# A change to a kernel

A Trainium2 kernel in raw Bass for eight cores. Each change is traced through the code before it is run; then its result is given, and at the end why.

## The inputs

From the reference program:

~~~python
D_MODEL = 1024
BATCH = 8
SEQ = 4096
DEPTH = 2
D_MIX = D_MODEL
D_A = D_MIX // 2
D_B = D_MIX - D_A
CHUNK = 128
H_A = 4
HD_A = D_A // H_A
H_B = 4
HD_B = D_B // H_B
CONV_W = 31
D_FF = 4 * D_MODEL
IN_COLS = 2 * D_A + 2 * D_B
EPS = 1e-6
def setup_inputs(seed: int = 0) -> dict:
    key = jax.random.key(seed)
    ks = jax.random.split(key, 20)
    f32 = jnp.float32
    nrm = lambda k, shape, scale: jax.random.normal(k, shape, f32) * scale
    return {
        "x": jax.random.normal(ks[0], (BATCH, SEQ, D_MODEL), f32),
        "norm1_g": 1.0 + nrm(ks[1], (DEPTH, D_MODEL), 0.05),
        "w_in": nrm(ks[2], (DEPTH, D_MODEL, IN_COLS), D_MODEL ** -0.5),
        "sgu_ln_g": 1.0 + nrm(ks[3], (DEPTH, D_A), 0.05),
        "sgu_ln_b": nrm(ks[4], (DEPTH, D_A), 0.02),
        "sgu_w": nrm(ks[5], (DEPTH, H_A, CHUNK, CHUNK), CHUNK ** -0.5),
        "sgu_b": 1.0 + nrm(ks[6], (DEPTH, H_A, CHUNK), 0.1),
        "conv_w": nrm(ks[7], (DEPTH, CONV_W, D_B), CONV_W ** -0.5),
        "conv_b": nrm(ks[8], (DEPTH, D_B), 0.02),
        "conv_ln_g": 1.0 + nrm(ks[9], (DEPTH, D_B), 0.05),
        "conv_ln_b": nrm(ks[10], (DEPTH, D_B), 0.02),
        "w_out": nrm(ks[11], (DEPTH, D_MIX, D_MODEL), D_MIX ** -0.5),
        "norm2_g": 1.0 + nrm(ks[12], (DEPTH, D_MODEL), 0.05),
        "w_ff1": nrm(ks[13], (DEPTH, D_MODEL, D_FF), D_MODEL ** -0.5),
        "w_ff2": nrm(ks[14], (DEPTH, D_FF, D_MODEL), D_FF ** -0.5),
        "final_g": 1.0 + nrm(ks[15], (D_MODEL,), 0.05),
    }
~~~

## The kernel

This version passes the check below. Parts that the changes do not touch are left out, as marked.

~~~python
import numpy as np
from contextlib import ExitStack
import concourse.bass as bass
import concourse.mybir as mybir
from concourse.bass_utils import run_bass_kernel_spmd
F32 = mybir.dt.float32
BF16 = mybir.dt.bfloat16
AF = mybir.ActivationFunctionType
ALU = mybir.AluOpType
AX = mybir.AxisListType
D = 1024
T = 4096
TB = 1024
# ... lines 14 to 17 left out
KW = 31
PH = 4
NM = TB // PH
NQ = (KW - 1 + PH - 1) // PH + 1
HALO = NQ - 1
NS = NQ * PH
O_G1, O_G2, O_GF, O_SLG, O_SLB, O_CB, O_CG, O_CBE = 0, 16, 32, 40, 48, 56, 88, 120
NPV = 152
T_WS, T_BIAS, T_TAP = 0, 1024, 2048
NPT = 2048 + 32 * NS
LI = 2
SLOTS = 8
FILLS = [("wi", 2), ("wi", 3), ("wi", 1), ("wi", 0)] + [("tap", g) for g in range(4)] + [("wo", 0), ("wo", 1)]
for _q in range(4):
    FILLS += [("w1", _q, 0), ("w1", _q, 1), ("w2", _q, 0), ("w2", _q, 1)]
NFILL = len(FILLS)
FILL_NO = {f: k for k, f in enumerate(FILLS)}
def slot_of(i, *fill):
    return (i * NFILL + FILL_NO[fill]) % SLOTS
def done_with(i, fill):
    kind = fill[0]
# ... lines 39 to 47 left out
def slot_before(i, *fill):
    n = i * NFILL + FILL_NO[fill] - SLOTS
    return done_with(n // NFILL, FILLS[n % NFILL]) if n >= 0 else None
# ... lines 51 to 60 left out
class Counts:
# ... lines 62 to 64 left out
    def sem(self, kind):
        if kind not in self.handle:
            self.handle[kind] = self.stack.enter_context(self.nc.semaphore("s_" + kind))
        return self.handle[kind]
    def tick(self, kind, *key, by=1):
        self.value[kind] = self.value.get(kind, 0) + by
        self.now[(kind,) + key] = self.value[kind]
        return self.sem(kind), by
    def dma(self, kind, *key):
        return self.tick(kind, *key, by=16)
class Waits:
    def __init__(self, engine, counts):
        self.engine, self.counts, self.seen = engine, counts, {}
    def wait_ge(self, kind, *key):
        v = self.counts.known.get((kind,) + key)
        if v is None:
            assert not self.counts.known, (kind,) + key
            return
        if self.seen.get(kind, 0) < v:
            self.engine.wait_ge(self.counts.sem(kind), v)
            self.seen[kind] = v
def build_once(known):
    nc = bass.Bass("TRN2", target_bir_lowering=False)
    xT = nc.dram_tensor("xT", [D, T], F32, kind="ExternalInput").ap()
    w_in = nc.dram_tensor("w_in", [2 * D, 2048], F32, kind="ExternalInput").ap()
    w_out = nc.dram_tensor("w_out", [2 * D, D], F32, kind="ExternalInput").ap()
    w_ff1 = nc.dram_tensor("w_ff1", [2 * D, DFF], F32, kind="ExternalInput").ap()
    w_ff2 = nc.dram_tensor("w_ff2", [2 * DFF, D], F32, kind="ExternalInput").ap()
    pv_d = nc.dram_tensor("pv", [128, NPV], F32, kind="ExternalInput").ap()
# ... lines 94 to 101 stand in the diff
        return st.enter_context(nc.sbuf_tensor(name, shape, dt))
    X = sb("X", [128, 8, TB], F32)
    H = sb("H", [128, 8, TB], BF16)
    MIX = sb("MIX", [128, 8, TB], BF16)
    U = sb("U", [128, 4, TB], BF16)
    VN = sb("VN", [128, 8, 512], BF16)
    Fb = sb("F", [128, 2, 8, 512], BF16)
    GP = sb("GP", [128, 4, PH, HALO + NM], BF16)
    TAIL = sb("TAIL", [128, 2, 4, PH, HALO], BF16)
    SIG = sb("SIG", [128, 2, 512], F32)
    RT = sb("RT", [128, 2, 512], F32)
    SQ = sb("SQ", [128, 2, 1024], BF16)
    CS = sb("CS", [128, 2, NM], BF16)
    NSD = sb("NSD", [128, 2, 512], F32)
    W = sb("W", [128, SLOTS, 8, 512], BF16)
    TP8 = sb("TP8", [128, 32, 128], BF16)
    NSF = sb("NSF", [128, 512], F32)
    PV = sb("PV", [128, NPV], F32)
    TAPS = sb("TAPS", [128, 32, NS], BF16)
    MASK = sb("MASK", [128, 32], BF16)
# ... lines 122 to 127 stand in the diff
    CBC = sb("CBC", [128, 32], F32)
    ST = sb("ST", [128, 8, 6], F32)
    MV = sb("MV", [128, 8, 2], F32)
    SDV = sb("SDV", [128, 8], F32)
    RV = sb("RV", [128, 8], F32)
    EPSC = sb("EPSC", [128, 1], F32)
    PSA = st.enter_context(nc.psum_tensor("ps", [128, 4096], F32))
    def bank(b, n=1):
        return PSA[:, b * 512:(b + n) * 512]
    F_f32 = Fb[:].rearrange("p a b c -> p (a b c)").bitcast(F32)
    MIX_f32 = MIX[:].rearrange("p a b -> p (a b)").bitcast(F32)
    X2 = U[:].rearrange("p a b -> p (a b)").rearrange("p (t c) -> p t c", c=512)
    SIGf = SIG[:].rearrange("p a b -> p (a b)")
    NSDf = NSD[:].rearrange("p a b -> p (a b)")
    PT = F_f32[:, 0:NPT]
    NJF = F_f32[:, NPT:NPT + 128]
    def gv(tc):
        return F_f32[:, tc * 512:(tc + 1) * 512]
    def cc_buf(gi):
# ... lines 147 to 154 stand in the diff
        return PV[:, off + i: off + i + 1]
    def xs(dc, tt):
        return X[:, dc, tsl(tt)]
    def ms(dc, tt):
        return MIX_f32[:, dc * 512:(dc + 1) * 512]
    def sqbuf(name, dc):
        return X2[:, dc, :] if name == "u" else VN[:, dc, :]
    def tapflat(slot):
        return W[:, slot, :, :].rearrange("p a b -> p (a b)")
    def mean_ap(gi):
        return RT[:, gi // 2, (gi % 2) * NM:(gi % 2 + 1) * NM]
    relu_slots = [SIG[:, 0, :], SIG[:, 1, :], RT[:, 0, :], RT[:, 1, :]]
    NL = LI * NB
    def place(i):
        return i // LI, i % LI
    def is_last(i):
        return i % LI == LI - 1
    def has_more(i):
        return is_last(i) and i + 1 < NL
    def carry_of(i):
        if i == 0:
            return [("sq1", 8), ("ss1", 1), ("h1", 8)]
        if i % LI:
# ... lines 178 to 181 left out
    def tensor_program():
        pe, on = nc.tensor, Waits(nc.tensor, C)
# ... lines 184 to 191 left out
        def claim(b, *by):
            if b in emptied:
                on.wait_ge(*emptied[b])
            emptied[b] = by
        def weights_in(i, *fill):
            if i == 0 and fill[0] == "wi" and fill[1] >= 2:
                return
            if fill[0] == "tap":
                if i >= LI:
                    on.wait_ge("tapld%d" % fill[1], i)
                return
            on.wait_ge("w%d" % slot_of(i, *fill), i, fill)
# ... lines 204 to 210 left out
        def gated(i, tt, gi):
# ... lines 212 to 216 left out
            if i == 0:
                on.wait_ge("wq%d" % gi, i, 2)
            for dc in range(8):
                on.wait_ge("h", i, "n1", tt, dc)
# ... lines 221 to 224 left out
            if i == 0:
                on.wait_ge("wq%d" % gi, i, 3)
# ... lines 227 to 231 left out
        def v_mm(i, tc):
# ... lines 233 to 237 left out
            for dc in range(8):
                on.wait_ge("h", i, "n1", tc // 4, dc)
# ... lines 240 to 242 left out
        def u_mm(i, cc, tt):
# ... lines 244 to 251 left out
            mm.then_inc(*C.tick("u", i, cc, tt))
        def conv_mm(i, gi):
# ... lines 254 to 256 left out
            on.wait_ge("spread%d" % gi, i)
# ... lines 258 to 279 left out
        def conv_var(i, pair):
            b = next_bank()
            claim(b, "cln", i, pair)
            var_bank[(i, pair)] = b
            for k in range(2):
                on.wait_ge("csq", i, 2 * pair + k)
                for a in range(PH):
                    mm = pe.matmul(bank(b)[:, k * NM:(k + 1) * NM], lhsT=ONESJ[:],
                                   rhs=SQ[:, k, a * NM:(a + 1) * NM], start=(a == 0), stop=(a == PH - 1))
            mm.then_inc(*C.tick("var", i, pair))
        def sgu_mm(i, h, cg):
            l = i % LI
            b = next_bank()
            claim(b, "sgu1", i, h, cg)
            sgu_bank[(i, h, cg)] = b
            for k in range(4):
                tc = cg * 4 + k
                on.wait_ge("vn", i, tc)
                mm = pe.matmul(bank(b)[:, k * 128:(k + 1) * 128], lhsT=VN[:, tc, h * 128:(h + 1) * 128],
                               rhs=WM[:, l * 4 + h, :], start=True, stop=True)
            mm.then_inc(*C.tick("sgu", i, h, cg))
        def wout_mm(i, tt, dco, b, kcs):
            s = slot_of(i, "wo", dco // 4)
            weights_in(i, "wo", dco // 4)
            for kc in kcs:
                if kc < 4:
                    on.wait_ge("sgu2", i, kc, tt)
                else:
                    on.wait_ge("gather%d" % (kc - 4), i)
                mm = pe.matmul(bank(b), lhsT=W[:, s, kc, (dco % 4) * 128:(dco % 4 + 1) * 128], rhs=mixv(kc, tt),
                               start=(kc == 0), stop=(kc == 7))
            if kcs[-1] == 7:
                mm.then_inc(*C.tick("wout", i, tt, dco))
                wout_bank[(i, tt, dco)] = b
        def wout_whole(i, tt, dco):
            b = next_bank()
            claim(b, "xo", i, tt, dco)
            wout_mm(i, tt, dco, b, range(8))
        def ff1_mm(i, q, tt, hc):
            s = slot_of(i, "w1", q, hc // 4)
            weights_in(i, "w1", q, hc // 4)
            b = next_bank()
            claim(b, "f", i, q, tt, hc)
            ff1_bank[(i, q, tt, hc)] = b
            for dc in range(8):
                on.wait_ge("h", i, "n2", tt, dc)
                mm = pe.matmul(bank(b), lhsT=W[:, s, dc, (hc % 4) * 128:(hc % 4 + 1) * 128], rhs=H[:, dc, tsl(tt)],
                               start=(dc == 0), stop=(dc == 7))
            mm.then_inc(*C.tick("ff1", i, q, tt, hc))
        def ff2_mm(i, q, tt, dco):
            s = slot_of(i, "w2", q, dco // 4)
            weights_in(i, "w2", q, dco // 4)
            b = next_bank()
            claim(b, "xf", i, q, tt, dco)
            ff2_bank[(i, q, tt, dco)] = b
            for hc in range(8):
                on.wait_ge("f", i, q, tt, hc)
# ... lines 337 to 342 stand in the diff
            more, last = has_more(i), is_last(i)
            set_banks([0, 1, 2, 3, 4, 5])
            carry = expand(carry_of(i))
            fol = following(4, len(carry))
            for gi in range(4):
                gated(i, 0, gi)
                for k in fol[gi]:
                    if carry[k][0] == "ss1":
                        norm_sum(i, "n1", 1, "u")
                    if carry[k][0] == "fs":
                        norm_sum(i - 1, "nf", 1, "v")
            for gi in range(4):
# ... lines 355 to 360 stand in the diff
                for hf in range(2):
                    claim(4 - hf, "add")
                    pe.matmul(bank(4 - hf), lhsT=ONESB[:], rhs=WM[:, hf * 4:hf * 4 + 4, :].rearrange("p a t -> p (a t)"),
                              start=True, stop=True).then_inc(*C.tick("wsum", hf))
            set_banks([0, 1, 2, 3])
            if i < LI:
                on.wait_ge("jones")
# ... lines 368 to 376 left out
            conv_var(i, 0)
            conv_mean(i, 2)
            conv_mm(i, 3)
            set_banks([0, 1, 2, 3, 4, 5])
            v_mm(i, 4)
            v_mm(i, 5)
            conv_mean(i, 3)
# ... lines 384 to 391 stand in the diff
            for h in range(4):
                sgu_mm(i, h, 0)
            for cc in range(4):
                u_mm(i, cc, 1)
            for h in range(4):
# ... lines 397 to 399 left out
            for dco in range(6):
                b = next_bank()
                claim(b, "xo", i, 0, dco)
# ... lines 403 to 412 left out
            for q in range(3):
# ... lines 414 to 419 left out
                pre = expand([("sq", 8), ("ss", 1)]) if more and q == 2 else []
                fol = following(16, len(pre))
                for k in range(16):
                    ff2_mm(i, q, k // 8, k % 8)
                    for j in fol[k]:
                        if pre[j][0] == "ss":
                            norm_sum(i + 1, "n1", 0, "u")
# ... lines 427 to 448 left out
    def scalar_program():
        act, on = nc.scalar, Waits(nc.scalar, C)
        def square(i, n, tt, dc, src, buf):
            if src is ms:
                on.wait_ge("xm%d" % dc, i, tt)
            elif i == 0 and n == "n1":
# ... lines 455 to 459 left out
            if dc == 0:
# ... lines 461 to 465 left out
                else:
                    if n == "n2":
                        on.wait_ge("sgu2", i, 3, 1)
                    elif i > 0:
                        on.wait_ge("ss", *((i - 1, "n2", 1) if tt == 0 else (i, "n1", 0)))
                    elif tt == 1:
                        on.wait_ge("ss", i, "n1", 0)
            act.activation(out=sqbuf(buf, dc), in_=src(dc, tt), func=AF.Square).then_inc(*C.tick("sq", i, n, tt, dc))
        def rstd(i, n, tt, ns, free=None):
# ... lines 475 to 478 left out
            act.activation(out=ns, in_=bank(6 + tt), func=AF.Ln, bias=EPSC[:], scale=1.0 / D).then_inc(*C.tick("ln", i, n, tt))
            on.wait_ge("ln", i, n, tt)
            act.activation(out=ns, in_=ns, func=AF.Exp, scale=-0.5).then_inc(*C.tick("rstd", i, n, tt))
        def rstd1(i, tt):
            rstd(i, "n1", tt, NSD[:, tt, :], ("h", i - 1, "n2", tt, 7) if i else None)
        def rstdf(i, tt):
            free = ("fin", i, 0, 7) if tt else (("fin", i - LI, 1, 7) if i >= LI else None)
            rstd(i, "nf", tt, NSF[:], free)
        def tanh(i, tt, gi):
            on.wait_ge("proj", i, tt, gi)
            if tt == 0 and gi < 2 and i > 0:
# ... lines 490 to 497 stand in the diff
                on.wait_ge("add")
                on.wait_ge("wm")
                on.wait_ge("tapcast")
            elif tc == 0:
                on.wait_ge("ff2", i - 1, 3, 1, 7)
            act.activation(out=gv(tc), in_=bank(v_bank.get((i, tc), 0)), func=AF.Gelu).then_inc(*C.tick("gv", i, tc))
        def u_gelu(i, cc, tt):
            on.wait_ge("u", i, cc, tt)
            if cc == 0:
                on.wait_ge("ss", i, "n1", 1)
            act.activation(out=U[:, cc, tsl(tt)], in_=bank(u_bank.get((i, cc, tt), 0)),
                           func=AF.Gelu).then_inc(*C.tick("ug", i, cc, tt))
        def conv_mean(i, gi):
# ... lines 511 to 513 left out
            act.activation(out=mean_ap(gi), in_=bank(m_bank.get((i, gi), 0))[:, 0:NM],
# ... lines 515 to 522 left out
        def ln_pair(i, p):
# ... lines 524 to 526 left out
            act.activation(out=RT[:, p, :], in_=bank(var_bank.get((i, p), 0)), func=AF.Ln, bias=EPSC[:],
                           scale=1.0 / 128.0).then_inc(*C.tick("cln", i, p))
            ts = slice(4 * p, 4 * p + 4)
            on.wait_ge("vstat", i, 4 * p + 3)
            act.activation(out=SDV[:, ts], in_=MV[:, ts, 1], func=AF.Ln, bias=EPSC[:],
                           scale=1.0).then_inc(*C.tick("vln", i, p))
            on.wait_ge("cln", i, p)
            act.activation(out=RT[:, p, :], in_=RT[:, p, :], func=AF.Exp, scale=-0.5).then_inc(*C.tick("crstd", i, p))
# ... lines 535 to 537 left out
            act.activation(out=RV[:, ts], in_=SDV[:, ts], func=AF.Exp, scale=-0.5).then_inc(*C.tick("vrstd", i, p))
        def silu(i, gi):
            l = i % LI
            on.wait_ge("cnorm", i, gi)
            on.wait_ge("tail", i, gi)
            cc = cc_buf(gi)
# ... lines 544 to 548 left out
        def relu(i, q, tt, hc):
# ... lines 550 to 558 left out
            act.activation(out=relu_slots[k % 4], in_=bank(ff1_bank.get((i, q, tt, hc), 0)),
# ... lines 560 to 563 left out
        for dc in range(8):
            square(0, "n1", 0, dc, xs, "u")
        rstd1(0, 0)
        for i in range(NL):
            more, last = has_more(i), is_last(i)
            carry = expand(carry_of(i))
            fol = following(4, len(carry))
            for gi in range(4):
                tanh(i, 0, gi)
                for k in fol[gi]:
                    what, dc = carry[k]
                    if what == "sq1":
                        square(i, "n1", 1, dc, xs, "u")
# ... lines 577 to 580 left out
            for gi in range(4):
                tanh(i, 1, gi)
# ... lines 583 to 593 left out
            silu(i, 0)
            silu(i, 1)
            conv_mean(i, 3)
            v_gelu(i, 4)
            v_gelu(i, 5)
# ... lines 599 to 609 stand in the diff
                square(i, "n2", 0, dco, xs, "v")
            square(i, "n2", 1, 0, xs, "u")
            n2_rstd(i, 0)
            for dco in range(1, 8):
                square(i, "n2", 1, dco, xs, "u")
            for q in range(3):
# ... lines 616 to 621 left out
                if more and q == 2:
                    for dc in range(8):
                        square(i + 1, "n1", 0, dc, ms, "u")
                    rstd(i + 1, "n1", 0, NSD[:, 0, :], ("h", i, "n2", 0, 7))
            for hc in range(8):
                relu(i, 3, 0, hc)
            for dco in range(8):
                if last:
                    square(i, "nf", 0, dco, xs, "v")
                else:
                    square(i + 1, "n1", 0, dco, xs, "u")
            side = side_of(i)
            fol = following(8, len(side))
            for hc in range(8):
                relu(i, 3, 1, hc)
                for j in fol[hc]:
# ... lines 638 to 640 left out
                    elif what == "sq1":
                        square(i + 1, "n1", 1, dc, ms, "u")
# ... lines 643 to 646 left out
            for dco in range(8):
                if last:
                    square(i, "nf", 1, dco, xs, "v")
                else:
                    square(i + 1, "n1", 1, dco, xs, "u")
        rstdf(NL - 1, 1)
    def vector_program():
        dve, on = nc.vector, Waits(nc.vector, C)
        def norm_h(i, n, tt, dc, src):
            l = i % LI
            on.wait_ge("pv", 0)
            on.wait_ge("rstd", i, n, tt)
            if n == "n2":
                on.wait_ge("u", i, 3, tt)
            elif i > 0:
                on.wait_ge("ff1", i - 1, 3, tt, 7)
# ... lines 663 to 671 stand in the diff
            on.wait_ge("rstd", i, "nf", tt)
            on.wait_ge("sq", i, "nf", tt, dc)
            on.wait_ge("xf", i, 3, tt, dc)
            dve.scalar_tensor_tensor(out=xs(dc, tt), in0=xs(dc, tt), scalar=pvc(O_GF, dc), in1=NSF[:], op0=ALU.mult,
                                     op1=ALU.mult).then_inc(*C.tick("fin", i, tt, dc))
        def final_step(i, tt, k):
            if k % 5 < 4:
                final_x(i, tt, (k // 5) * 4 + k % 5)
        def gate(i, tt, gi):
            on.wait_ge("tanh", i, tt, gi)
            if i and not is_last(i):
# ... lines 683 to 712 stand in the diff
                              axis=AX.X).then_inc(*C.tick("cbs"))
        def late_consts():
            on.wait_ge("cbm")
            dve.tensor_tensor(out=CBC[:].rearrange("p (g a) -> p g a", a=PH),
                              in0=PV[:, O_CB:O_CB + 32].rearrange("p (g a) -> p g a", a=PH),
                              in1=bank(5)[:, 0:8].unsqueeze(2).to_broadcast([128, 8, PH]),
                              op=ALU.add).then_inc(*C.tick("cbc"))
            on.wait_ge("wsum", 1)
            for lh in range(8):
                o = dve.scalar_tensor_tensor(out=ADD[:, lh, :], in0=bank(4 - lh // 4)[:, (lh % 4) * 128:(lh % 4 + 1) * 128],
                                             scalar=pvc(O_SLB, lh), in1=PT[:, T_BIAS + lh * 128:T_BIAS + (lh + 1) * 128],
                                             op0=ALU.mult, op1=ALU.add)
            o.then_inc(*C.tick("add"))
        def conv_red(i, gi):
            l, b0 = i % LI, 4 + 2 * (gi % 2)
# ... lines 728 to 732 left out
            dve.tensor_reduce(out=CS[:, gi % 2, :], in_=bank(b0, 2).rearrange("p (a m) -> p m a", a=PH), op=ALU.add,
                              axis=AX.X).then_inc(*C.tick("csum", i, gi))
            dve.tensor_copy(out=TAIL[:, l, gi], in_=GP[:, gi, :, NM:NM + HALO]).then_inc(*C.tick("tail", i, gi))
        def conv_evac(i, gi):
            l, b0 = i % LI, 4 + 2 * (gi % 2)
# ... lines 738 to 740 left out
            elif gi == 0:
                on.wait_ge("wout", i - 1, 1, 7)
                if not is_last(i):
                    on.wait_ge("h", i, "n1", 1, 7)
            if gi == 2:
                on.wait_ge("glu", i, 1, 3)
            if gi == 3:
                on.wait_ge("h", i, "n1", 1, 7)
            cc = cc_buf(gi)
            for a in range(PH):
                k = (l * 4 + gi) * 4 + a
                e = dve.scalar_tensor_tensor(out=cc[:, a * NM:(a + 1) * NM],
                                             in0=bank(b0 + a // 2)[:, (a % 2) * NM:(a % 2 + 1) * NM],
                                             scalar=CBC[:, k:k + 1], in1=mean_ap(gi), op0=ALU.add, op1=ALU.add)
            e.then_inc(*C.tick("evac", i, gi))
        def conv_norm(i, gi):
            on.wait_ge("crstd", i, gi // 2)
            on.wait_ge("csq", i, gi)
            c3 = cc_buf(gi).rearrange("p (a m) -> p a m", a=PH)
            rs = mean_ap(gi).unsqueeze(1).to_broadcast([128, PH, NM])
            dve.tensor_tensor(out=c3, in0=c3, in1=rs, op=ALU.mult).then_inc(*C.tick("cnorm", i, gi))
# ... lines 762 to 768 left out
        def v_norm(i, tc):
# ... lines 770 to 774 left out
            dve.tensor_scalar(out=VN[:, tc, :], in0=gv(tc), scalar1=MV[:, tc, 0:1], scalar2=RV[:, tc:tc + 1],
                              op0=ALU.subtract, op1=ALU.mult).then_inc(*C.tick("vn", i, tc))
        def sgu(i, h, cg):
            l = i % LI
            k = (cg * 4 + h) % 2
            on.wait_ge("sgu", i, h, cg)
            on.wait_ge("add")
            on.wait_ge("var", i, 1)
            if cg * 4 + h >= 2:
                p = cg * 4 + h - 2
                on.wait_ge("sgu2", i, p % 4, p // 4)
            tmp = SQ[:, k, 0:512]
            dve.scalar_tensor_tensor(out=tmp.rearrange("p (i t) -> p i t", i=4),
                                     in0=bank(sgu_bank.get((i, h, cg), 0)).rearrange("p (i t) -> p i t", i=4),
                                     scalar=pvc(O_SLG, l * 4 + h),
                                     in1=ADD[:, l * 4 + h, :].unsqueeze(1).to_broadcast([128, 4, 128]),
                                     op0=ALU.mult, op1=ALU.add).then_inc(*C.tick("sgu1", i, h, cg))
# ... lines 792 to 798 stand in the diff
            if i % LI == 0:
# ... lines 800 to 806 stand in the diff
            if q:
                on.wait_ge("ff2", i, q - 1, tt, 7)
            else:
                on.wait_ge("vn", i, 7)
            dve.tensor_tensor(out=Fb[:, tt, hc, :], in0=bank(ff1_bank.get((i, q, tt, hc), 0)),
                              in1=relu_slots[(q * 16 + tt * 8 + hc) % 4], op=ALU.mult).then_inc(*C.tick("f", i, q, tt, hc))
        def ff2_add(i, q, tt, dco):
            on.wait_ge("ff2", i, q, tt, dco)
            if q == 0:
                on.wait_ge("sq", i, "n2", tt, dco)
                on.wait_ge("h", i, "n2", tt, dco)
            else:
                on.wait_ge("xf", i, q - 1, tt, dco)
            dve.tensor_tensor(out=xs(dco, tt), in0=bank(ff2_bank.get((i, q, tt, dco), 0)), in1=xs(dco, tt),
# ... lines 821 to 837 stand in the diff
            nb, l = place(i)
            more, last = has_more(i), is_last(i)
            on.wait_ge("tailzero")
            for gi in range(4):
                if i > 0:
                    on.wait_ge("conv", i - 1, gi)
                    on.wait_ge("gout%d" % gi, i - 1)
                if i >= LI:
                    on.wait_ge("tail", i - LI, gi)
            dve.tensor_copy(out=GP[:, :, :, 0:HALO], in_=TAIL[:, l]).then_inc(*C.tick("halo", i))
            carry = expand(carry_of(i))
            fol = following(4, len(carry))
            for gi in range(4):
                gate(i, 0, gi)
                for k in fol[gi]:
                    what, dc = carry[k]
                    if what == "h1":
                        norm_h(i, "n1", 1, dc, xs)
# ... lines 856 to 900 left out
            for dco in range(1, 6):
                wout_add(i, 1, dco)
                if dco >= 2:
                    norm_h(i, "n2", 0, 2 * dco - 4, xs)
                    norm_h(i, "n2", 0, 2 * dco - 3, xs)
            wout_add(i, 1, 6)
            wout_add(i, 1, 7)
            for q in range(3):
                fol = following(8, 9)
                for hc in range(8):
                    ff1_mul(i, q, 0, hc)
                    if q == 0:
                        for k in fol[hc]:
                            if k:
                                norm_h(i, "n2", 1, k - 1, xs)
# ... lines 916 to 921 left out
            for dco in range(8):
                ff2_add(i, 3, 0, dco)
                if more:
                    norm_h(i + 1, "n1", 0, dco, ms)
            side = side_of(i)
            fol = following(8, len(side))
            for hc in range(8):
                ff1_mul(i, 3, 1, hc)
                for j in fol[hc]:
# ... lines 931 to 933 left out
                    elif what == "h0":
                        norm_h(i + 1, "n1", 0, k, xs)
            for dco in range(8):
                ff2_add(i, 3, 1, dco)
                if more:
                    norm_h(i + 1, "n1", 1, dco, ms)
        for k in range(10):
            final_step(NL - 1, 1, k)
    def pool_program():
        gp, on = nc.gpsimd, Waits(nc.gpsimd, C)
        src_of = {
            "wi": lambda l, f: w_in[l * D:(l + 1) * D, f[1] * 512:(f[1] + 1) * 512],
            "wo": lambda l, f: w_out[l * D:(l + 1) * D, f[1] * 512:(f[1] + 1) * 512],
            "w1": lambda l, f: w_ff1[l * D:(l + 1) * D, f[1] * 1024 + f[2] * 512:f[1] * 1024 + f[2] * 512 + 512],
# ... lines 948 to 964 stand in the diff
                if fill[0] == "tap":
                    continue
                s = slot_of(i, *fill)
                src = src_of[fill[0]](l, fill).rearrange("(kc p) c -> p kc c", p=128)
                if i == 0 and fill[0] == "wi" and fill[1] >= 2:
                    if fill[1] == 2:
                        continue
                    for q in range(4):
                        for c2 in (3, 2):
                            src = src_of["wi"](0, ("wi", c2)).rearrange("(kc p) c -> p kc c", p=128)
                            gp.dma_start(out=W[:, slot_of(0, "wi", c2), :, q * 128:(q + 1) * 128],
                                         in_=src[:, :, q * 128:(q + 1) * 128]).then_inc(*C.dma("wq%d" % q, 0, c2))
                            if c2 == 3:
                                C.now[("wq%d" % q, 0, 3)] = 32
                    continue
# ... lines 980 to 985 stand in the diff
    def sync_program():
        sp, on = nc.sync, Waits(nc.sync, C)
        def x_load(i, tt, dc):
            nb = i // LI
            if i > 0:
                on.wait_ge("out%d%d" % (tt, dc // 4), i - 1)
            t0 = nb * TB + tt * 512
            sp.dma_start(out=xs(dc, tt), in_=xT[dc * 128:(dc + 1) * 128, t0:t0 + 512]).then_inc(*C.dma("x%d" % dc, i, tt))
        def x_ahead(i, tt, dc):
            nb = i // LI
            t0 = nb * TB + tt * 512
            if tt == 0:
                on.wait_ge("wout", i - 1, 1, 7)
            else:
                on.wait_ge("h", i, "n1", 0, dc)
# ... lines 1001 to 1026 stand in the diff
            on.wait_ge("fin", i, tt, hf * 4 + 3)
            dst = outT.rearrange("(dc p) t -> p dc t", p=128)[:, hf * 4:hf * 4 + 4, c0:c0 + 512]
            sp.dma_start(out=dst, in_=X[:, hf * 4:hf * 4 + 4, tsl(tt)]).then_inc(*C.dma("out%d%d" % (tt, hf), i))
        for dc in range(8):
            x_load(0, 0, dc)
        sp.dma_start(out=PV[:], in_=pv_d).then_inc(*C.dma("pv", 0))
        for dc in range(8):
            x_load(0, 1, dc)
        sp.dma_start(out=PT, in_=pt_d).then_inc(*C.dma("pt", 0))
        for i in range(NL):
            more = has_more(i)
            if i >= LI:
                for gi in range(4):
                    on.wait_ge(*slot_before(i, "tap", gi))
                    on.wait_ge("tapst%d" % gi, i % LI)
                    s = slot_of(i, "tap", gi)
                    sp.dma_start(out=tapflat(s), in_=tapd[(i % LI) * 4 + gi]).then_inc(*C.dma("tapld%d" % gi, i))
            if i >= LI and i % LI == 0:
# ... lines 1045 to 1048 left out
            for gi in range(4):
# ... lines 1050 to 1052 left out
                if i < LI:
                    on.wait_ge("taps", i, gi, PH - 1)
                    sp.dma_start(out=tapd[(i % LI) * 4 + gi],
                                 in_=tapflat(slot_of(i, "tap", gi))).then_inc(*C.dma("tapst%d" % gi, i))
            spread_in(i, 3)
# ... lines 1058 to 1063 stand in the diff
            gather_in(i, 1)
            gather_out(i, 2)
# ... lines 1066 to 1074 stand in the diff
                for hf in range(2):
                    out_store(i, 0, hf)
        for hf in range(2):
            out_store(NL - 1, 1, hf)
        for tt in range(2):
            for hf in range(2):
                on.wait_ge("out%d%d" % (tt, hf), NL - 1)
    proj_banks, v_bank, u_bank, m_bank, var_bank = {}, {}, {}, {}, {}
    sgu_bank, wout_bank, ff1_bank, ff2_bank = {}, {}, {}, {}
# ... lines 1084 to 1095 left out
def prep_shared(inp):
    f = lambda a: np.ascontiguousarray(np.asarray(a, dtype=np.float32))
    pv = np.zeros((128, NPV), np.float32)
    pv[:, O_G1:O_G1 + 16] = f(inp["norm1_g"]).reshape(2, 8, 128).transpose(2, 0, 1).reshape(128, 16)
    pv[:, O_G2:O_G2 + 16] = f(inp["norm2_g"]).reshape(2, 8, 128).transpose(2, 0, 1).reshape(128, 16)
    pv[:, O_GF:O_GF + 8] = f(inp["final_g"]).reshape(8, 128).T
# ... lines 1102 to 1118 stand in the diff
        "w_out": f(inp["w_out"]).reshape(2 * D, D),
        "w_ff1": f(inp["w_ff1"]).reshape(2 * D, DFF),
        "w_ff2": f(inp["w_ff2"]).reshape(2 * DFF, D),
        "pv": pv,
        "pt": pt,
    }
_CACHE = {}
def kernel(**inputs):
    x = np.asarray(inputs["x"], dtype=np.float32)
    B = x.shape[0]
    shared = prep_shared(inputs)
    if "prog" not in _CACHE:
        _CACHE["prog"] = build_program()
    nc = _CACHE["prog"]
# ... lines 1133 to 1143 stand in the diff
~~~

## The check

Each version is built for the chip and then run in the instruction-level simulator with its race detector on. The run must end, and the outputs must be finite and agree with the reference within bounds. A version can fail by a data race, a semaphore race, a deadlock, NaN or inf, wrong values, a read of memory that it has not written, or a refusal by the build. The simulator fills memory that was never written with NaN and refuses most reads of bytes that still belong to an earlier tile.

## Change 1, to the kernel above

~~~diff
--- before.py
+++ after.py
@@ -94,8 +94,9 @@
     pt_d = nc.dram_tensor("pt", [128, NPT], F32, kind="ExternalInput").ap()
     outT = nc.dram_tensor("outT", [D, T], F32, kind="ExternalOutput").ap()
     tapd = nc.dram_tensor("tapd", [8, 128, 4096], BF16, kind="Internal").ap()
-    spd = nc.dram_tensor("spd", [4, 128, TB], BF16, kind="Internal").ap()
-    gad = nc.dram_tensor("gad", [4, 128, TB], BF16, kind="Internal").ap()
+    spd = nc.dram_tensor("spd", [4, PH, 128, NM], BF16, kind="Internal").ap()
+    gad = nc.dram_tensor("gad", [4, PH, 128, NM], BF16, kind="Internal").ap()
+    wbd = nc.dram_tensor("wbd", [LI, NFILL, 128, 4096], BF16, kind="Internal").ap()
     st = ExitStack()
     C = Counts(nc, st, known)
     def sb(name, shape, dt):
@@ -122,6 +123,7 @@
     WM = sb("WM", [128, 8, 128], BF16)
     ADD = sb("ADD", [128, 8, 128], F32)
     ONESB = sb("ONESB", [128, 128], BF16)
+    SEL = sb("SEL", [128, 128], BF16)
     ONESJ = sb("ONESJ", [128, 128], BF16)
     NEGJ = sb("NEGJ", [128, 128], BF16)
     CBS = sb("CBS", [128, 8], F32)
@@ -147,8 +149,10 @@
         return (MIX_f32[:, 0:1024], MIX_f32[:, 1024:2048], SIGf, NSDf)[gi]
     def tsl(tt):
         return slice(tt * 512, (tt + 1) * 512)
-    def byphase(ap):
-        return ap.rearrange("p (m j) -> p j m", j=PH)
+    def chunks(ap):
+        return ap.rearrange("p (c j m) -> p c j m", c=4, j=PH)
+    def phases(ap):
+        return ap.rearrange("p j (c m) -> p c j m", c=4)
     def mixv(kc, tt):
         return MIX[:, kc, :].rearrange("p (j m) -> p j m", j=PH)[:, :, tt * 128:(tt + 1) * 128]
     def pvc(off, i):
@@ -337,6 +341,9 @@
                 mm = pe.matmul(bank(b), lhsT=W[:, s, hc, (dco % 4) * 128:(dco % 4 + 1) * 128], rhs=Fb[:, tt, hc, :],
                                start=(hc == 0), stop=(hc == 7))
             mm.then_inc(*C.tick("ff2", i, q, tt, dco))
+        on.wait_ge("sel")
+        claim(0, "jones")
+        pe.matmul(bank(0)[:, 0:128], lhsT=SEL[:], rhs=SEL[:], start=True, stop=True).then_inc(*C.tick("selmm"))
         on.wait_ge("ones")
         norm_sum(0, "n1", 0, "u")
         for i in range(NL):
@@ -355,6 +362,7 @@
                 gated(i, 1, gi)
             if i == 0:
                 on.wait_ge("cbs")
+                on.wait_ge("njf")
                 claim(5, "cbc")
                 pe.matmul(bank(5)[:, 0:8], lhsT=NJF, rhs=CBS[:], start=True, stop=True).then_inc(*C.tick("cbm"))
                 on.wait_ge("wm")
@@ -384,8 +392,8 @@
             v_mm(i, 6)
             v_mm(i, 7)
             u_mm(i, 0, 0)
+            conv_var(i, 1)
             u_mm(i, 1, 0)
-            conv_var(i, 1)
             u_mm(i, 2, 0)
             u_mm(i, 3, 0)
             set_banks([6, 7, 0, 1, 2, 3, 4, 5])
@@ -490,8 +498,8 @@
                 on.wait_ge("f", i - 1, 3, 1, 7)
             elif tt or gi >= 2:
                 on.wait_ge("glu", i, *((tt, gi - 2) if gi >= 2 else (0, gi + 2)))
-            act.activation(out=SIG[:, gi % 2, :], in_=bank(proj_banks.get((i, tt, gi), (0, 0))[1]), func=AF.Tanh,
-                           scale=0.5).then_inc(*C.tick("tanh", i, tt, gi))
+            act.activation(out=SIG[:, gi % 2, :], in_=bank(proj_banks.get((i, tt, gi), (0, 0))[1]), func=AF.Sigmoid
+                           ).then_inc(*C.tick("tanh", i, tt, gi))
         def v_gelu(i, tc):
             on.wait_ge("v", i, tc)
             if i == 0:
@@ -599,11 +607,12 @@
             conv_sq(i, 3)
             v_gelu(i, 6)
             v_gelu(i, 7)
-            for cc in range(4):
-                u_gelu(i, cc, 0)
+            u_gelu(i, 0, 0)
             ln_pair(i, 1)
             silu(i, 2)
             silu(i, 3)
+            for cc in range(1, 4):
+                u_gelu(i, cc, 0)
             for cc in range(4):
                 u_gelu(i, cc, 1)
             for dco in range(8):
@@ -663,9 +672,6 @@
             if src is ms:
                 on.wait_ge("xm%d" % dc, i, tt)
             ho, ns, xa = H[:, dc, tsl(tt)], NSD[:, tt, :], src(dc, tt)
-            if n == "n1":
-                ho = byphase(ho)
-                xa, ns = (t.rearrange("p (j m) -> p j m", j=PH) for t in (xa, ns))
             dve.scalar_tensor_tensor(out=ho, in0=xa, scalar=pvc(O_G1 if n == "n1" else O_G2, l * 8 + dc), in1=ns,
                                      op0=ALU.mult, op1=ALU.mult).then_inc(*C.tick("h", i, n, tt, dc))
         def final_x(i, tt, dc):
@@ -683,30 +689,34 @@
                 on.wait_ge("h", i, "n1", 1, 7)
             if i and is_last(i):
                 on.wait_ge("wout", i - 1, 1, 7)
-            dve.scalar_tensor_tensor(out=mixv(4 + gi, tt), in0=byphase(SIG[:, gi % 2, :]), scalar=1.0,
-                                     in1=byphase(bank(proj_banks.get((i, tt, gi), (0, 0))[0])), op0=ALU.add,
-                                     op1=ALU.mult).then_inc(*C.tick("glu", i, tt, gi))
+            dve.tensor_tensor(out=phases(mixv(4 + gi, tt)), in0=chunks(SIG[:, gi % 2, :]),
+                              in1=chunks(bank(proj_banks.get((i, tt, gi), (0, 0))[0])), op=ALU.mult).then_inc(*C.tick("glu", i, tt, gi))
         def taps(i, k):
             l, gi, a = i % LI, k // 5, k % 5 - 1
             if a < 0:
                 lg = l * 16 + gi * 4
                 on.wait_ge("mask")
                 on.wait_ge("tapcast")
-                dve.tensor_tensor(out=TP8[:, lg:lg + 4, :].rearrange("p g (s c) -> p g s c", c=32),
-                                  in0=TAPS[:, lg:lg + 4, 32:36].unsqueeze(3).to_broadcast([128, 4, 4, 32]),
-                                  in1=MASK[:].unsqueeze(1).unsqueeze(1).to_broadcast([128, 4, 4, 32]),
+                dve.tensor_tensor(out=TP8[:, lg:lg + 4, :].rearrange("p g (c s) -> p g c s", c=32),
+                                  in0=TAPS[:, lg:lg + 4, 32:36].unsqueeze(2).to_broadcast([128, 4, 32, 4]),
+                                  in1=MASK[:].unsqueeze(1).unsqueeze(3).to_broadcast([128, 4, 32, 4]),
                                   op=ALU.mult).then_inc(*C.tick("tap8", i, gi))
                 return
             before = slot_before(i, "tap", gi)
             if before is not None:
                 on.wait_ge(*before)
+                n = i * NFILL + FILL_NO[("tap", gi)] - SLOTS
+                on.wait_ge("ws%d" % slot_of(i, "tap", gi), n)
             lg = l * 4 + gi
-            out = tapflat(slot_of(i, "tap", gi))[:, a * 1024:(a + 1) * 1024].rearrange("p (s c) -> p s c", c=32)
-            dve.tensor_tensor(out=out, in0=TAPS[:, lg * 4 + a, 0:32].unsqueeze(2).to_broadcast([128, 32, 32]),
-                              in1=MASK[:].unsqueeze(1).to_broadcast([128, 32, 32]),
+            out = tapflat(slot_of(i, "tap", gi))[:, a * 1024:(a + 1) * 1024].rearrange("p (q c s) -> p q c s", c=32, s=PH)
+            dve.tensor_tensor(out=out, in0=TAPS[:, lg * 4 + a, 0:32].rearrange("p (q s) -> p q s", s=PH).unsqueeze(2)
+                              .to_broadcast([128, 8, 32, PH]),
+                              in1=MASK[:].unsqueeze(1).unsqueeze(3).to_broadcast([128, 8, 32, PH]),
                               op=ALU.mult).then_inc(*C.tick("taps", i, gi, a))
         def cast_taps():
             on.wait_ge("pt", 0)
+            dve.tensor_scalar(out=NJF, in0=ONESJ[:], scalar1=-1.0 / 128, scalar2=None,
+                              op0=ALU.mult).then_inc(*C.tick("njf"))
             dve.tensor_copy(out=TAPS[:].rearrange("p a s -> p (a s)"),
                             in_=PT[:, T_TAP:T_TAP + 32 * NS]).then_inc(*C.tick("tapcast"))
             dve.tensor_reduce(out=CBS[:], in_=PV[:, O_CB:O_CB + 32].rearrange("p (g a) -> p g a", a=PH), op=ALU.add,
@@ -792,7 +802,7 @@
             on.wait_ge("sgu1", i, h, cg)
             on.wait_ge("ug", i, h, cg)
             on.wait_ge("silu", i, 1)
-            dve.tensor_tensor(out=mixv(h, cg), in0=byphase(tmp), in1=byphase(U[:, h, tsl(cg)]),
+            dve.tensor_tensor(out=phases(mixv(h, cg)), in0=chunks(tmp), in1=chunks(U[:, h, tsl(cg)]),
                               op=ALU.mult).then_inc(*C.tick("sgu2", i, h, cg))
         def wout_add(i, tt, dco):
             on.wait_ge("wout", i, tt, dco)
@@ -800,7 +810,8 @@
                 on.wait_ge("x%d" % dco, i, tt)
             else:
                 on.wait_ge("sq", i, "n1", tt, dco)
-            dve.tensor_tensor(out=xs(dco, tt), in0=bank(wout_bank.get((i, tt, dco), 0)), in1=xs(dco, tt),
+            dve.tensor_tensor(out=chunks(xs(dco, tt)), in1=chunks(xs(dco, tt)),
+                              in0=bank(wout_bank.get((i, tt, dco), 0)).rearrange("p (j c m) -> p c j m", j=PH, c=4),
                               op=ALU.add).then_inc(*C.tick("xo", i, tt, dco))
         def ff1_mul(i, q, tt, hc):
             on.wait_ge("relu", i, q, tt, hc)
@@ -821,17 +832,9 @@
                               op=ALU.add).then_inc(*C.tick("xf", i, q, tt, dco))
         dve.memset(ONESB[:], 1.0).then_inc(*C.tick("ones"))
         dve.memset(EPSC[:], EPS).then_inc(*C.tick("eps"))
+        on.wait_ge("selmm")
         for t, v in ((ONESJ[:], 1.0), (NEGJ[:], -1.0 / 128)):
-            dve.memset(t, 0.0).then_inc(*C.tick("jz", v))
-            on.wait_ge("jz", v)
-            for j in range(PH):
-                o = dve.memset(t[32 * j:32 * j + 32, 32 * j:32 * j + 32], v)
-            o.then_inc(*C.tick("jones"))
-        dve.memset(NJF, 0.0).then_inc(*C.tick("jz", 2))
-        on.wait_ge("jz", 2)
-        for j in range(PH):
-            o = dve.memset(NJF[32 * j:32 * j + 32, 32 * j:32 * j + 32], -1.0 / 128)
-        o.then_inc(*C.tick("jones"))
+            dve.tensor_scalar(out=t, in0=bank(0)[:, 0:128], scalar1=v, scalar2=None, op0=ALU.mult).then_inc(*C.tick("jones"))
         for dc in range(8):
             norm_h(0, "n1", 0, dc, xs)
         for i in range(NL):
@@ -948,17 +951,31 @@
             "w2": lambda l, f: w_ff2[l * DFF + f[1] * 1024:l * DFF + (f[1] + 1) * 1024, f[2] * 512:(f[2] + 1) * 512],
         }
         def consts():
-            gp.memset(MASK[:], 0.0).then_inc(*C.tick("mz", 0))
-            for j in range(PH):
-                on.wait_ge("mz", j)
-                o = gp.affine_select(out=MASK[:], in_=MASK[:], pattern=[[-1, 32]], compare_op=ALU.not_equal, fill=0.5,
-                                     base=-32 * j, channel_multiplier=1)
-                o.then_inc(*(C.tick("mz", j + 1) if j < PH - 1 else C.tick("mask")))
+            gp.memset(MASK[:], 1.0).then_inc(*C.tick("mz", 0))
+            on.wait_ge("mz", 0)
+            gp.affine_select(out=MASK[:], in_=MASK[:], pattern=[[-PH, 32]], compare_op=ALU.is_ge, fill=0.0, base=0,
+                             channel_multiplier=1).then_inc(*C.tick("mz", 1))
+            on.wait_ge("mz", 1)
+            gp.affine_select(out=MASK[:], in_=MASK[:], pattern=[[PH, 32]], compare_op=ALU.is_ge, fill=0.0, base=PH - 1,
+                             channel_multiplier=-1).then_inc(*C.tick("mask"))
             gp.memset(TAIL[:], 0.0).then_inc(*C.tick("tailzero"))
             on.wait_ge("pt", 0)
-            gp.affine_select(out=WM[:], in_=PT[:, T_WS:T_WS + 1024].rearrange("p (a t) -> p a t", a=8),
-                             pattern=[[0, 8], [1, 128]], compare_op=ALU.is_ge, fill=0.0, base=0,
-                             channel_multiplier=-1).then_inc(*C.tick("wm"))
+            on.wait_ge("mask")
+            on.wait_ge("tailzero")
+            for j in range(PH):
+                rows = slice(32 * j, 32 * j + 32)
+                if j:
+                    on.wait_ge("wmq", j - 1)
+                w = gp.affine_select(out=WM[rows].rearrange("p a (j m) -> p a j m", j=PH),
+                                     in_=PT[rows, T_WS:T_WS + 1024].rearrange("p (a j m) -> p a j m", a=8, j=PH),
+                                     pattern=[[0, 8], [1, PH], [PH, 32]], compare_op=ALU.is_ge, fill=0.0, base=-j,
+                                     channel_multiplier=-PH)
+                w.then_inc(*(C.tick("wmq", j) if j < PH - 1 else C.tick("wm")))
+        gp.memset(SEL[:], 0.0).then_inc(*C.tick("sz"))
+        on.wait_ge("sz")
+        gp.affine_select(out=SEL[:].rearrange("p (c j) -> p c j", j=PH), in_=SEL[:].rearrange("p (c j) -> p c j", j=PH),
+                         pattern=[[0, 32], [1, PH]], compare_op=ALU.not_equal, fill=1.0, base=0,
+                         channel_multiplier=-1).then_inc(*C.tick("sel"))
         for i in range(NL):
             l = i % LI
             for fill in FILLS:
@@ -980,6 +997,13 @@
                 before = slot_before(i, *fill)
                 if before is not None:
                     on.wait_ge(*before)
+                n = i * NFILL + FILL_NO[fill] - SLOTS
+                if 0 <= n < LI * NFILL and FILLS[n % NFILL][0] != "tap":
+                    on.wait_ge("ws%d" % s, n)
+                if i >= LI:
+                    on.wait_ge("ws%d" % slot_of(l, *fill), l * NFILL + FILL_NO[fill])
+                    gp.dma_start(out=tapflat(s), in_=wbd[l, FILL_NO[fill]]).then_inc(*C.dma("w%d" % s, i, fill))
+                    continue
                 gp.dma_start(out=W[:, s, :, :], in_=src).then_inc(*C.dma("w%d" % s, i, fill))
                 if i == 0 and fill == ("wi", 0):
                     consts()
@@ -1001,26 +1025,31 @@
             sp.dma_start(out=ms(dc, tt), in_=xT[dc * 128:(dc + 1) * 128, t0:t0 + 512]).then_inc(*C.dma("xm%d" % dc, i, tt))
         def spread_out(i, gi):
             on.wait_ge("glu", i, 1, gi)
-            sp.dma_start(out=spd[gi], in_=MIX[:, 4 + gi, :]).then_inc(*C.dma("sout%d" % gi, i))
+            sp.dma_start(out=spd[gi].rearrange("a (c j) m -> (a c) (j m)", j=PH),
+                         in_=MIX[:, 4 + gi, :]).then_inc(*C.dma("sout%d" % gi, i))
         def spread_in(i, gi):
             on.wait_ge("sout%d" % gi, i)
             if i > 0:
                 on.wait_ge("gout%d" % gi, i - 1)
                 on.wait_ge("conv", i - 1, gi)
-            src = spd[gi].rearrange("(a c) (j m) -> j c a m", a=PH, j=PH)
-            for j in range(PH):
-                sp.dma_start(out=GP[32 * j:32 * j + 32, gi, :, HALO:HALO + NM],
-                             in_=src[j]).then_inc(*C.dma("spread%d" % gi, i))
+            sp.dma_start(out=GP[:, gi, :, HALO:HALO + NM],
+                         in_=spd[gi].rearrange("a p m -> p a m")).then_inc(*C.dma("spread%d" % gi, i))
         def gather_out(i, gi):
             on.wait_ge("silu", i, gi)
-            sp.dma_start(out=gad[gi].rearrange("p (a m) -> p a m", a=PH),
+            sp.dma_start(out=gad[gi].rearrange("a p m -> p a m"),
                          in_=GP[:, gi, :, HALO:HALO + NM]).then_inc(*C.dma("gout%d" % gi, i))
         def gather_in(i, gi):
             on.wait_ge("gout%d" % gi, i)
-            src = gad[gi].rearrange("(j c) (a m) -> a c j m", j=PH, a=PH)
-            for a in range(PH):
-                sp.dma_start(out=MIX[32 * a:32 * a + 32, 4 + gi, :].rearrange("p (j m) -> p j m", j=PH),
-                             in_=src[a]).then_inc(*C.dma("gather%d" % gi, i))
+            sp.dma_start(out=MIX[:, 4 + gi, :],
+                         in_=gad[gi].rearrange("a (c j) m -> (a c) (j m)", j=PH)).then_inc(*C.dma("gather%d" % gi, i))
+        def keep(i, *fill):
+            n, s = i * NFILL + FILL_NO[fill], slot_of(i, *fill)
+            if i == 0 and fill[0] == "wi" and fill[1] >= 2:
+                for q in range(4):
+                    on.wait_ge("wq%d" % q, 0, fill[1])
+            else:
+                on.wait_ge("w%d" % s, i, fill)
+            sp.dma_start(out=wbd[i, FILL_NO[fill]], in_=tapflat(s)).then_inc(*C.dma("ws%d" % s, n))
         def out_store(i, tt, hf):
             nb = i // LI
             c0 = nb * TB + tt * 512
@@ -1058,6 +1087,9 @@
             if i >= LI and i % LI == 0:
                 for dc in range(8):
                     x_load(i, 1, dc)
+            if i < LI:
+                for cg in (2, 3, 1, 0):
+                    keep(i, "wi", cg)
             gather_out(i, 0)
             gather_out(i, 1)
             gather_in(i, 0)
@@ -1066,9 +1098,21 @@
             gather_out(i, 3)
             gather_in(i, 2)
             gather_in(i, 3)
+            if i < LI:
+                keep(i, "wo", 0)
+                keep(i, "wo", 1)
+                for q in range(4):
+                    for k in range(2):
+                        keep(i, "w1", q, k)
+                    for k in range(2):
+                        keep(i, "w2", q, k)
+                    if q == 0 and more:
+                        for dc in range(8):
+                            x_ahead(i + 1, 0, dc)
             if more:
-                for dc in range(8):
-                    x_ahead(i + 1, 0, dc)
+                if i >= LI:
+                    for dc in range(8):
+                        x_ahead(i + 1, 0, dc)
                 for dc in range(8):
                     x_ahead(i + 1, 1, dc)
             if is_last(i):
@@ -1102,17 +1146,18 @@
     pv[:, O_SLG:O_SLG + 8] = f(inp["sgu_ln_g"]).reshape(8, 128).T
     pv[:, O_SLB:O_SLB + 8] = f(inp["sgu_ln_b"]).reshape(8, 128).T
     def phase(a):
-        return np.tile(f(a).reshape(32, 32).T, (PH, 1))
+        return np.repeat(f(a).reshape(32, 32).T, PH, axis=0)
     pv[:, O_CB:O_CB + 32] = phase(inp["conv_b"])
     pv[:, O_CG:O_CG + 32] = phase(inp["conv_ln_g"])
     pv[:, O_CBE:O_CBE + 32] = phase(inp["conv_ln_b"])
     pt = np.zeros((128, NPT), np.float32)
-    pt[:, T_WS:T_WS + 1024] = f(inp["sgu_w"]).transpose(3, 0, 1, 2).reshape(128, 1024)
-    pt[:, T_BIAS:T_BIAS + 1024] = np.broadcast_to(f(inp["sgu_b"]).reshape(1, 1024), (128, 1024))
+    order = np.arange(128).reshape(32, PH).T.reshape(128)
+    pt[:, T_WS:T_WS + 1024] = f(inp["sgu_w"])[:, :, order][:, :, :, order].transpose(3, 0, 1, 2).reshape(128, 1024)
+    pt[:, T_BIAS:T_BIAS + 1024] = np.broadcast_to(f(inp["sgu_b"])[:, :, order].reshape(1, 1024), (128, 1024))
     cw = f(inp["conv_w"]).reshape(2, KW, 16, 32)
-    tp = np.zeros((PH, 32, 2, 16, NS), np.float32)
+    tp = np.zeros((32, PH, 2, 16, NS), np.float32)
     for j in range(PH):
-        tp[j, :, :, :, j:j + KW] = cw[:, ::-1].transpose(3, 0, 2, 1)
+        tp[:, j, :, :, j:j + KW] = cw[:, ::-1].transpose(3, 0, 2, 1)
     pt[:, T_TAP:] = tp.reshape(128, 32 * NS)
     return {
         "w_in": f(inp["w_in"]).reshape(2 * D, 2048),
@@ -1133,11 +1178,11 @@
     in_maps = []
     for b in range(B):
         m = dict(shared)
-        m["xT"] = np.ascontiguousarray(x[b].reshape(T // 512, 128, PH, D).transpose(3, 0, 2, 1).reshape(D, T))
+        m["xT"] = np.ascontiguousarray(x[b].reshape(T // 128, 32, PH, D).transpose(3, 0, 2, 1).reshape(D, T))
         in_maps.append(m)
     res = run_bass_kernel_spmd(nc, in_maps, core_ids=list(range(B)))
     out = np.empty((B, T, D), np.float32)
     for b in range(B):
-        o = np.asarray(res.results[b]["outT"]).reshape(D, T // 512, PH, 128)
+        o = np.asarray(res.results[b]["outT"]).reshape(D, T // 128, PH, 32)
         out[b] = o.transpose(1, 3, 2, 0).reshape(T, D)
     return out
~~~

### Trace

1. The diff, hunk by hunk.
- DRAM: `spd` and `gad` become [4, PH, 128, NM]. New `wbd` [LI, NFILL, 128, 4096] in bf16.
- SBUF: new `SEL`, 256 bytes a partition.
- `byphase` is replaced by `chunks` and `phases`.
- PE: a `SEL` matmul into bank 0, a `njf` wait, `conv_var(i, 1)` moved ahead of `u_mm(i, 1, 0)`.
- ACT: Tanh becomes Sigmoid; `ln_pair(i, 1)` and `silu` 2, 3 move ahead of three `u_gelu` calls.
- DVE: `norm_h`, `gate`, `taps`, `cast_taps`, `sgu`, `wout_add` and the constants.
- Pool: `MASK`, `WM`, `SEL`, the `ws` waits, refills from `wbd`.
- SP: spread and gather as single DMAs, new `keep`, moved `x_ahead`.
- Host: layouts of `pv`, `pt`, `xT` and the output.

2. Token order. `xT` now has columns (chunk, j, m) with token = 128·chunk + 4m + j. `norm_h` writes H in that order, so `v_mm` gives partition 32j + m. `order[32j+m] = 4m+j` permutes both axes of `sgu_w` and the bias. The `WM` mask for row block j keeps -j - 4p + jt + 4mt >= 0, which is t >= s with p counted from the block's start. The Trainium skill does not say how `affine_select` counts channels in a partition slice; a count from the slice start makes it right.

3. Mixer layout. `phases(mixv)` puts (c, j, m) at j·256 + tt·128 + 32c + m, so the time quad is 128tt + 32c + m, as the convolution needs. `wout_mm` emits (j, c, m); `wout_add` reads the bank as `"p (j c m) -> p c j m"` against `chunks(xs)`. These agree. Three free dimensions are also what the old TP8 `tensor_tensor` had.

4. Spread and gather. `"a (c j) m -> (a c) (j m)"` has a stride 32768 = 32·1024, so both groups merge and MIX [128, 1024] fits. Reading `"a p m -> p a m"` gives GP partition 4c + j. The host uses `np.repeat` and `tp[:, j]`, which is the same order. One increment of 16 replaces four; `spread` and `gather` values come from `C.now`, so the waits follow.

5. Taps. MASK is 1 where p//4 = c. The old 0.5 compensated for tanh + 1 = 2·sigmoid; Sigmoid with 1.0 agrees. Output column q·128 + 4c + s takes tap index 4q + s. `unsqueeze(1).unsqueeze(3)` gives [128, 1, 32, 1], which broadcasts correctly.

6. Constants. `SEL` is 1 at partition j, column 4c + j, for j in 0..3. Its product is 1 where the columns agree mod 4, so `ONESJ` and `NEGJ` have the right groups. PE waits `sel`, DVE waits `selmm`, and the next user of bank 0 waits `jones` through `claim(0, "jones")`. Pool writes `SEL` before its loop, so no cycle forms. `NJF` reads `ONESJ` on DVE with no direct `jones` wait. The Trainium skill denies that issue order alone makes a same-engine read safe. Once `gate(0, 0, 0)` has run, the chain jones, proj, tanh covers it; the call site of `cast_taps` is left out.

7. Does the reorder on ACT deadlock? `u_gelu(i, 1, 0)` now follows `silu(i, 3)`, which waits `cnorm` from DVE. A DVE order with `sgu(i, 1, 0)` before `conv_norm(i, 3)` would hang. That order is in left-out lines. On PE, with six banks, `conv_var` takes a bank emptied by `gv` and needs no `ug` of cc 1 to 3. Nothing printed makes a cycle.

8. Space in bytes: X through Fb 98304; GP 8448, TAIL 512; SIG, RT, SQ, CS, NSD 17408; W 65536; TP8 8192; NSF 2048; PV 608; TAPS 2304; MASK 64; WM 2048; ADD 4096; ONESB, ONESJ, NEGJ, SEL 1024; small vectors 484. The sum is 211076. The usable space is about 208 KiB, so it fits, barring large padding.

9. `keep` at i = 0. For wi 2 and 3 it waits all four `wq`; `C.now` holds 32 for both, which covers both DMAs. Pool's wo 0 is n = 8 in slot 0 and waits `ws0` of n = 0, stored by SP after `spread_in(0, 3)`. wo is needed only later, so there is no cycle. In block 1, `x_ahead(2, 0, dc)` follows the q = 0 stores, ahead of its need at q = 2. The later fills need earlier PE work and the stores of earlier fills.

10. Who waits for the store's read of W before the slot is rewritten? Pool does it with `on.wait_ge("ws%d" % s, n)`. At i = 2, fills 52..55 wait n = 44..47. DVE `taps` at i = 1 writes fills 30..33 and waits n = 22..25. The remaining writer is SP's tap reload for i >= LI.

11. At i = 2, tap g is fill 2·26 + 4 + g = 56..59, in slots 0..3. The previous users are n = 48..51: w1 3 0, w1 3 1, w2 3 0, w2 3 1 of block 1. `keep(1, "w1"/"w2", 3, k)` reads slots 0..3 by `sp.dma_start(out=wbd[i, FILL_NO[fill]], in_=tapflat(s))` and increments `ws0..ws3`.

12. The writer is `sp.dma_start(out=tapflat(s), in_=tapd[...])`. Its printed waits are `on.wait_ge(*slot_before(i, "tap", gi))`, whose argument is a compute tick or other release of the old fill as in the kernel before, and `tapst`. The diff does not change `done_with`, and `ws` did not exist before, so neither is the new store's completion.

13. Is the store ordered by another route? Pool skips tap fills by `continue`. Its read-back waits at i = 2 name l = 0. `ws` for n = 48..51 is waited only when block 3 reads l = 1. Between the two DMAs SP waits in `x_ahead` and `out_store` for `h` and `fin`, which DVE can reach without the store. So no `ws` wait orders them.

14. Does the shared SP queue order them? The Trainium skill's DMA page says that nothing orders DMAs across the 16 engines and that the author's ordering is the completion semaphore. Within one engine it guarantees only that an earlier read is finished when a later descriptor completes. The kernel itself waits `gout` before `spread_in` rewrites GP and `out` before `x_load` rewrites X, both on this queue. The tap reload lacks the like wait.

15. Weighing: the arithmetic and new layouts agree. The main fault is an unordered read of W slots 0..3 by block 1's stores against the tap reload of block 2. The data would usually be read long before, so a race report is likelier than wrong values. A detector that trusts one queue's order would let it pass. The left-out DVE order is a smaller risk. The forecast is a data race.

Verdict before the run: it fails with a data race (chance of passing: 27 in 100).

### Result

The version passed the check. It also gave the right result on a Trainium2 chip.

## Why change 1 passed

A near version failed with a data race:

~~~text
RaceCondition: Serialization hazard (Pool instruction with Q7 core 2 reading SBUF partitions 32-47 then Pool instruction with Q7 core 0 reading SBUF partitions 32-47): the earlier instruction is Pool instruction #19 and engine Pool is only synchronized with Pool instructions through #18 when the current instruction issues; two Q7 cores both reading, or both writing, the same 16 SBUF partitions at the same time can corrupt data and hang the Pool engine (seen on trn2 hardware). Make the Pool engine wait for the earlier instruction's completion before it issues the current one.
Earlier instruction:
[cut]
~~~

From that version to this one:

~~~diff
--- before.py
+++ after.py
@@ -961,11 +961,15 @@
             gp.memset(TAIL[:], 0.0).then_inc(*C.tick("tailzero"))
             on.wait_ge("pt", 0)
+            on.wait_ge("mask")
+            on.wait_ge("tailzero")
             for j in range(PH):
                 rows = slice(32 * j, 32 * j + 32)
+                if j:
+                    on.wait_ge("wmq", j - 1)
                 w = gp.affine_select(out=WM[rows].rearrange("p a (j m) -> p a j m", j=PH),
                                      in_=PT[rows, T_WS:T_WS + 1024].rearrange("p (a j m) -> p a j m", a=8, j=PH),
                                      pattern=[[0, 8], [1, PH], [PH, 32]], compare_op=ALU.is_ge, fill=0.0, base=-j,
                                      channel_multiplier=-PH)
-            w.then_inc(*C.tick("wm"))
+                w.then_inc(*(C.tick("wmq", j) if j < PH - 1 else C.tick("wm")))
         gp.memset(SEL[:], 0.0).then_inc(*C.tick("sz"))
         on.wait_ge("sz")
~~~

The fragile place is `WM`. The change splits one full-height `gp.affine_select` into four on 32-row slices `rows`. Q7 cores are counted from the operand's start partition (a settled fact), so in a slice starting at 32 core 0 reads partitions 32-47. In an instruction starting at 0, core 2 reads them. The skill's GPSIMD page says that consecutive Pool instructions are no barrier between cores.

The near version's message reports that pair: core 2, then core 0, both reading 32-47, with Pool synchronized only through #18 while the earlier one is #19. It does not name the lines. Likely #19 is the last `MASK` select, which starts at 0 and reads `MASK`; the memset of `TAIL` reads nothing. The later one is likely the `WM` slice of `j` = 1, the slice that starts at 32. `on.wait_ge("mask")` then closes the reported pair. `on.wait_ge("tailzero")` orders the memset of `TAIL`, whose cores write, before the slices, and `wmq` orders the slices among themselves. Whether each wait alone is needed was not run.

The four selects cover separate rows, and only the last ticks `wm`, after the `wmq` waits for the others, so readers of `WM` see all four.

The trace in hindsight. Step 14 went wrong. It quoted that an earlier read "is finished when a later descriptor completes", then treated the tap reload as unordered. The hazard is write after read: `keep` reads W slots 0..3, and the later reload on the same SP queue writes them. Both move a [128, 4096] tile through `tapflat(s)`, and if the skill's descriptor swizzle, which its page gives for a transfer to 128 partitions, holds for the store's reads too, each partition falls to the same SDMA engine in both, so the quoted rule favours the order. That this is why the detector was silent is likely; no message says so. The waits on `gout` and `out` show caution at similar places, not that the queue gives no such order. Steps 11 to 13 count correctly: no `ws` wait covers n = 48..51 before the reload.

No step visited the Pool waits in `consts`. Step 2 looked only at the mask arithmetic and left the channel count open. The diff printed `on.wait_ge("mask")`, `on.wait_ge("tailzero")` and `on.wait_ge("wmq", j - 1)` before slices with new start partitions. The space sum of 211076 recounts correctly.

To carry over. When a full-height Pool instruction is split into slices starting at other partitions, recount which Q7 core touches each 16 partitions and look for a completion wait on the Pool instructions before. For a store followed by a load into the same tile on one DMA queue, separate write-after-read from read-after-write and check that both spread over the engines alike.
